# A change to a kernel

A Trainium2 kernel in Tile for eight cores. Each change is traced through the code before it is run; then its result is given, and at the end why.

## The inputs

From the reference program:

~~~python
D_MODEL = 4096
BATCH = 1
SEQ = 256
DEPTH = 1
MEM_LEN = 256
MIX_WIDTH = D_MODEL
DIFF_WIDTH = MIX_WIDTH // 2
FOURIER_WIDTH = MIX_WIDTH // 4
MEM_WIDTH = MIX_WIDTH - DIFF_WIDTH - FOURIER_WIDTH
DIFF_HEAD_DIM = 128
DIFF_HEADS = DIFF_WIDTH // (2 * DIFF_HEAD_DIM)
DIFF_V_DIM = 2 * DIFF_HEAD_DIM
FOURIER_GROUPS = 4
FOURIER_GROUP_DIM = FOURIER_WIDTH // FOURIER_GROUPS
MEM_HEADS = 4
MEM_HEAD_DIM = MEM_WIDTH // MEM_HEADS
Q_BLOCK = 128
RMS_EPS = 1e-6
LAMBDA_STD = 0.1
SPLIT_WIDTHS = (DIFF_WIDTH, DIFF_WIDTH, DIFF_WIDTH, DIFF_WIDTH,
                FOURIER_WIDTH, FOURIER_WIDTH,
                MEM_WIDTH, MEM_WIDTH)
IN_COLS = 4 * DIFF_WIDTH + 2 * FOURIER_WIDTH + 2 * MEM_WIDTH
kernel_name = 'hybrid_diffattn_fnet_memxattn_encoder'
_drawn_inputs = setup_float32
def setup_float32(seed: int = 0) -> dict:
    key = jax.random.key(0)
    ks = jax.random.split(key, 16)
    f32 = jnp.float32
    x = jax.random.normal(ks[0], (BATCH, SEQ, D_MODEL), f32)
    mem = jax.random.normal(ks[1], (BATCH, MEM_LEN, D_MODEL), f32)
    g_in = 1.0 + 0.02 * jax.random.normal(ks[2], (DEPTH, D_MODEL), f32)
    w_in = jax.random.normal(ks[3], (DEPTH, D_MODEL, IN_COLS), f32) * D_MODEL ** -0.5
    g_mem = 1.0 + 0.02 * jax.random.normal(ks[4], (DEPTH, D_MODEL), f32)
    w_mem_k = jax.random.normal(ks[5], (DEPTH, D_MODEL, MEM_WIDTH), f32) * D_MODEL ** -0.5
    w_mem_v = jax.random.normal(ks[6], (DEPTH, D_MODEL, MEM_WIDTH), f32) * D_MODEL ** -0.5
    lam_q1 = LAMBDA_STD * jax.random.normal(ks[7], (DEPTH, DIFF_HEAD_DIM), f32)
    lam_k1 = LAMBDA_STD * jax.random.normal(ks[8], (DEPTH, DIFF_HEAD_DIM), f32)
    lam_q2 = LAMBDA_STD * jax.random.normal(ks[9], (DEPTH, DIFF_HEAD_DIM), f32)
    lam_k2 = LAMBDA_STD * jax.random.normal(ks[10], (DEPTH, DIFF_HEAD_DIM), f32)
    g_subln = 1.0 + 0.02 * jax.random.normal(ks[11], (DEPTH, DIFF_V_DIM), f32)
    w_fourier = jax.random.normal(ks[12], (DEPTH, FOURIER_WIDTH, FOURIER_WIDTH), f32) * FOURIER_WIDTH ** -0.5
    w_out = jax.random.normal(ks[13], (DEPTH, MIX_WIDTH, D_MODEL), f32) * MIX_WIDTH ** -0.5
    g_final = 1.0 + 0.02 * jax.random.normal(ks[14], (D_MODEL,), f32)
    return {'x': x, 'mem': mem, 'g_in': g_in, 'w_in': w_in, 'g_mem': g_mem, 'w_mem_k': w_mem_k,
            'w_mem_v': w_mem_v, 'lam_q1': lam_q1, 'lam_k1': lam_k1, 'lam_q2': lam_q2, 'lam_k2': lam_k2,
            'g_subln': g_subln, 'w_fourier': w_fourier, 'w_out': w_out, 'g_final': g_final}
def setup_float32(seed=0):
    import zlib
    import numpy as np
    out = dict(_drawn_inputs(seed))
    spreads = {}
    factors = {'g_in': 4.2,
     'g_mem': 8.0,
     'lam_k1': 45.6,
     'lam_q2': 5.559,
     'lam_k2': 3.766,
     'g_subln': 30.589,
     'g_final': 7.747,
     'lam_q1': 3.979}
    for name, (base, spread) in spreads.items():
        noise = np.random.default_rng([zlib.crc32(name.encode()), seed]).standard_normal(out[name].shape)
        drawn = base * np.exp(spread * noise) if base else spread * noise
        out[name] = __import__('jax').numpy.asarray(drawn.astype(out[name].dtype))
    for name, factor in factors.items():
        out[name] = (out[name] * factor).astype(out[name].dtype)
    return out
def setup_inputs():
    return {k: jnp.asarray(v).astype(jnp.bfloat16) for k, v in setup_float32(0).items()}
~~~

## The kernel

This version passes the check below.

~~~python
import numpy as np
import concourse.bass as bass
import concourse.tile as tile
from concourse import mybir
from concourse.replica_groups import get_cc_xor_peer_info
F32 = mybir.dt.float32
BF = mybir.dt.bfloat16
HF = mybir.dt.float16
AF = mybir.ActivationFunctionType
ALU = mybir.AluOpType
AX = mybir.AxisListType
ET = mybir.EngineType
GROUPS = [list(range(8))]
D = 4096
S = 256
EPS = 1e-6
SHARD8 = ("core_a", "core_b", "hbm")
def input_shard_spec():
    return {
        "mem": (None, SHARD8, None),
        "g_final": (SHARD8,),
        "w_mem_k": (None, None, SHARD8),
        "w_mem_v": (None, None, SHARD8),
        "w_fourier": (None, None, SHARD8),
        "w_out": (None, None, SHARD8),
    }
def kernel(tc, ins, outs):
    nc = tc.nc
    x, mem = ins["x"][0], ins["mem"][0]
    w_in = ins["w_in"][0]
    out = outs[0][0]
    def const(arr, name):
        return nc.inline_tensor(np.ascontiguousarray(arr), name=name)
    slopes = np.array([2.0 ** (-8.0 * (h + 1) / 8) for h in range(8)], np.float32)
    c_slope = const(np.repeat(-slopes[:, None], 128, axis=1), "c_slope")
    SYNC = mybir.DependencyInfo(mybir.DependencyClass.Sync, mybir.DependencyReason.DATA)
    NOSYNC = mybir.DependencyInfo(mybir.DependencyClass.NoSync, mybir.DependencyReason.DATA)
    queued = []
    def paced(i, depth=None):
        depth = depth or (6 if len(queued) < 45 else 4)
        if queued:
            tc.add_manual_dep(i.ins, queued[-1].name, NOSYNC)
        if len(queued) >= depth:
            tc.add_manual_dep(i.ins, queued[-depth].name, SYNC)
        queued.append(i.ins)
    def gated(i, behind):
        tc.add_manual_dep(i.ins, behind.name, SYNC)
    with (
        tc.tile_pool(name="cst", bufs=1) as cst,
        tc.tile_pool(name="big", bufs=1) as big,
        tc.tile_pool(name="wk", bufs=2) as wk,
        tc.tile_pool(name="ps", bufs=1, space=bass.MemoryType.PSUM) as ps,
        tc.manual_schedule(engines={ET.PE, ET.Activation, ET.DVE}),
    ):
        xraw = big.tile([128, 4, 8, 256], BF, name="xraw", tag="xm")
        xv = x.rearrange("(T t) c -> t T c", t=32)
        def load_x(q, b, eng):
            return eng.dma_start(
                out=xraw[32 * b : 32 * b + 32, q], in_=xv[:, :, q * 1024 + b * 256 : q * 1024 + b * 256 + 256]
            )
        SEG = {"uz": 8192, "q": 0, "k": 2048, "v": 4096, "qz": 10240, "zd": 6144}
        ORDER = ("uz", "q", "k", "v")
        w1t = [big.tile([128, 8320 if q == 1 else 8192], BF, name=f"w1_{q}", tag=f"w1_{q}") for q in range(4)]
        w1 = [t_[:, 0:8192].rearrange("p (s j n) -> p s j n", s=4, j=8) for t_ in w1t]
        xTt = big.tile([128, 8320], BF, name="xT", tag="xT")
        xT = xTt[:, 0:8192].rearrange("p (q j t) -> p q j t", q=4, j=8)
        wq = [big.tile([128, 2, 8, 256], BF, name=f"wq_{q}", tag=f"wq_{q}") for q in range(4)]
        W = {}
        for q in range(4):
            for i, s in enumerate(ORDER):
                W[s, q] = w1[q][:, i]
            W["qz", q] = wq[q][:, 0]
            W["zd", q] = wq[q][:, 1]
        ones_b = cst.tile([128, 128], BF, name="ones_b")
        nc.vector.memset(ones_b[:], 1.0 / 256)
        g1 = cst.tile([128, 4, 8], BF, name="g1")
        load_x(0, 1, nc.scalar)
        load_x(0, 0, nc.sync)
        load_x(0, 3, nc.gpsimd)
        load_x(0, 2, nc.scalar)
        nc.scalar.preload_act_table_set("trig_and_small")
        nc.scalar.dma_start(out=g1[:], in_=ins["g_in"][0].rearrange("(q p jj) -> p q jj", q=4, jj=8))
        pid_sp = nc.sync.partition_id()
        pid_pool = nc.gpsimd.partition_id()
        def load_w2(s, q, j, n):
            return nc.sync.dma_start(
                out=W[s, q][:, j : j + n, :],
                in_=w_in[q * 1024 : (q + 1) * 1024, bass.ds(pid_sp * 256 + SEG[s], 256)].rearrange(
                    "(p jj) n -> p jj n", jj=8
                )[:, j : j + n, :],
            )
        def load_w(s, q, js=(0, 4)):
            for j in js:
                paced(load_w2(s, q, j, 4))
        icol = wk.tile([128, 129], mybir.dt.int32, name="icol", tag="tr", bufs=4)
        irow = wk.tile([128, 2], mybir.dt.int32, name="irow", tag="mx")
        nc.gpsimd.iota(irow[:], pattern=[[1, 2]], base=0, channel_multiplier=2)
        nc.gpsimd.iota(icol[:], pattern=[[1, 129]], base=0, channel_multiplier=0)
        rowf = cst.tile([128, 2], F32, name="rowf")
        ph = wk.tile([128, 2, 2, 129], mybir.dt.int32, name="ph", tag="e")
        npi = cst.tile([128, 1], F32, name="npi")
        fd_h = cst.tile([128, 2, 2, 129], BF, name="fd_h")
        nc.vector.memset(npi[:], -np.pi)
        nc.vector.tensor_copy(rowf[:], irow[:])
        for w in range(2):
            for a in range(2):
                nc.vector.tensor_scalar(ph[:, w, a], icol[:], rowf[:, a : a + 1], (192.0, 0.0)[w], ALU.mult, ALU.add)
        nc.vector.tensor_scalar(ph[:], ph[:], 255, None, ALU.bitwise_and)
        nc.scalar.activation(fd_h[:], ph[:], AF.Sin, bias=npi[:], scale=2 * np.pi / 256)
        idist = wk.tile([128, 2, 256], mybir.dt.int32, name="idist", tag="sc")
        nc.gpsimd.iota(idist[:], pattern=[[128, 2], [-1, 256]], base=0, channel_multiplier=1)
        distt = cst.tile([128, 2, 256], BF, name="distt")
        ident = cst.tile([128, 128], BF, name="ident")
        mask = cst.tile([128, 32], F32, name="mask")
        for j in (0, 2):
            paced(load_w2("uz", 0, j, 2))
        for s in ORDER[1:]:
            load_w(s, 0, (0,))
        for i, s in enumerate(ORDER):
            load_w(s, 0, (4,))
            paced(load_x(1, i, nc.sync))
        load_w("zd", 0)
        for q in (1, 2, 3):
            for i, s in enumerate(ORDER):
                load_w(s, q)
                if q < 3 and i < 2:
                    for b in (2 * i, 2 * i + 1):
                        paced(load_x(q + 1, b, nc.sync))
        mraw = cst.tile([128, 1024], BF, name="mraw")
        gm = cst.tile([128, 32], BF, name="gm")
        for b in range(4):
            gated(nc.gpsimd.dma_start(out=mraw[32 * b : 32 * b + 32, :], in_=mem[:, b * 1024 : b * 1024 + 1024]), queued[20])
        gated(nc.gpsimd.dma_start(out=gm[:], in_=ins["g_mem"][0].rearrange("(p jj) -> p jj", jj=32)), queued[20])
        lamv = cst.tile([1, 4, 128], BF, name="lamv")
        for i, k in enumerate(("lam_q1", "lam_k1", "lam_q2", "lam_k2")):
            gated(nc.gpsimd.dma_start(out=lamv[:, i, :], in_=ins[k][0:1, :]), queued[28])
        slope = cst.tile([128, 1], F32, name="slope")
        gated(nc.gpsimd.dma_start(out=slope[:], in_=c_slope[bass.ds(pid_pool, 1), :].rearrange("o p -> p o")), queued[30])
        gsub = cst.tile([128, 2], BF, name="gsub")
        gated(nc.gpsimd.dma_start(out=gsub[:], in_=ins["g_subln"][0].rearrange("(e p) -> p e", p=128)), queued[35])
        grow = cst.tile([1, 512], BF, name="grow")
        gated(nc.gpsimd.dma_start(out=grow[:], in_=ins["g_final"].rearrange("(o n) -> o n", o=1)), queued[36])
        fd_t = cst.tile([128, 2, 2, 256], BF, name="fd_t")
        gfin = cst.tile([128, 512], BF, name="gfin")
        nc.gpsimd.partition_broadcast(gfin[:], grow[:])
        load_w("zd", 1)
        load_w("zd", 2)
        load_w("qz", 0)
        load_w("zd", 3)
        for q in range(1, 4):
            load_w("qz", q)
        mem_gate = queued[-9]
        wkt = big.tile([128, 2, 32, 128], BF, name="wkt", tag="w1_2")
        wf = cst.tile([128, 4, 2, 128], BF, name="wf")
        for i, k in enumerate(("w_mem_k", "w_mem_v")):
            for r in range(0, 32, 8):
                paced(nc.sync.dma_start(
                    out=wkt[:, i, r : r + 8], in_=ins[k][0].rearrange("(p jj) n -> p jj n", jj=32)[:, r : r + 8, :]
                ))
            if i == 0:
                paced(nc.sync.dma_start(out=wf[:], in_=ins["w_fourier"][0].rearrange("(g p a) n -> p g a n", g=4, a=2)))
        wot = [big.tile([128, 8192 + 128 * q], BF, name=f"wo{q}", tag=("w1_3", "xT")[q]) for q in range(2)]
        wo = [t_[:, 0:8192].rearrange("p (c n) -> p c n", c=16) for t_ in wot]
        def load_wo(q, i, c, a=0, b=4):
            r0 = q * 2048 + i * 512
            paced(nc.sync.dma_start(
                out=wo[q][:, 4 * i + a : 4 * i + b, c * 256 : c * 256 + 256],
                in_=ins["w_out"][0][r0 + a * 128 : r0 + b * 128, c * 256 : c * 256 + 256].rearrange("(c p) n -> p c n", p=128),
            ), (5 if c == 1 and i > 0 else 4) if q == 0 else (6 if i < 2 or b < 4 or a else 5))
        for c in range(2):
            for i in range(4):
                load_wo(0, i, c)
        ones_d = cst.tile([128, 128], BF, name="ones_d")
        nc.vector.memset(ones_d[:], 1.0 / D)
        epst = cst.tile([128, 1], F32, name="epst")
        nc.vector.memset(epst[:], EPS)
        g1f = cst.tile([128, 4, 8], F32, name="g1f")
        def mm(o, l, r, first, last):
            nc.tensor.matmul(o, l, r, start=first, stop=last, skip_group_check=True)
        def psw(shape, name, dt=F32):
            return ps.tile(shape, dt, name=name, tag="w", bufs=3)
        xpart = cst.tile([128, 4, 8], F32, name="xpart")
        def prep_x(q):
            for jj in range(8):
                tr = wk.tile([128, 256], BF, name="tr", tag="tr", bufs=4)
                nc.vector.transpose(
                    tr[:].rearrange("p (T t) -> p T t", t=32),
                    xraw[:, q].rearrange("p T (i jj) -> p T i jj", jj=8)[:, :, :, jj],
                )
                if q == 0 and jj == 0:
                    nc.vector.tensor_copy(g1f[:], g1[:])
                if (q == 0 and jj not in (0, 3, 6)) or (q == 1 and jj % 2):
                    nc.scalar.activation(xT[:, q, jj, :], tr[:], AF.Copy, scale=g1f[:, q, jj : jj + 1])
                else:
                    nc.vector.tensor_scalar(xT[:, q, jj, :], tr[:], g1f[:, q, jj : jj + 1], None, ALU.mult)
        def squares_x(q):
            for T in range(8):
                junk = wk.tile([128, 256], BF, name="junk", tag="junk", bufs=1)
                nc.scalar.activation(junk[:], xraw[:, q, T, :], AF.Square, accum_out=xpart[:, q, T : T + 1])
        def rsqrt(dst, mean, eps=None):
            nc.scalar.activation(dst, mean, AF.Ln, bias=(epst[:] if eps is None else eps))
            nc.scalar.activation(dst, dst, AF.Exp, scale=-0.5)
        TAGS = {"uz": "A0", "q": "A1", "k": "A2", "v": "A3", "zd": "A4", "qz": "A0"}
        acc = {s: ps.tile([128, 2, 256], F32, name=f"{s}p", tag=TAGS[s]) for s in ORDER + ("zd",)}
        def proj(s, q, j0=0, j1=8):
            for jj in range(j0, j1):
                f, l = (q == 0 and jj == 0), (q == 3 and jj == 7)
                xc = xT[:, q, jj, :]
                w = W[s, q][:, jj, :]
                for c in range(2):
                    if s == "v":
                        mm(acc[s][:, c, :], xc[:, c * 128 : c * 128 + 128], w, f and c == 0, l)
                    else:
                        mm(acc[s][:, c, :], w[:, c * 128 : c * 128 + 128], xc, f and c == 0, l)
        warm = psw([128, 128], "warm")
        for i in range(38):
            mm(warm[:], ones_b[:], ones_b[:], True, True)
        prep_x(0)
        for j in (0, 4):
            for s in ORDER:
                proj(s, 0, j, j + 4)
        proj("zd", 0)
        prep_x(1)
        squares_x(0)
        squares_x(1)
        for s in ORDER:
            proj(s, 1)
        prep_x(2)
        squares_x(2)
        prep_x(3)
        squares_x(3)
        for s in ORDER:
            proj(s, 2)
        nc.scalar.activation(distt[:], idist[:], AF.Abs)
        nc.scalar.preload_act_table_set("natural_log_exp_and_others")
        nc.vector.tensor_scalar(ident[:], distt[:, 0, 0:128], 0.0, None, ALU.is_equal)
        nc.vector.tensor_reduce(mask[:], ident[:].rearrange("p (b t) -> p t b", t=32), axis=AX.X, op=ALU.add)
        ps1 = cst.tile([128, 8], F32, name="ps1")
        nc.vector.tensor_reduce(ps1[:], xpart[:].rearrange("p q T -> p T q"), axis=AX.X, op=ALU.add)
        md = wk.tile([128, 8, 32], F32, name="md", tag="md", bufs=1)
        nc.vector.tensor_tensor(
            md[:], ps1[:].unsqueeze(2).to_broadcast([128, 8, 32]), mask[:].unsqueeze(1).to_broadcast([128, 8, 32]), ALU.mult
        )
        mdf = md[:].rearrange("p T t -> p (T t)")
        md2 = cst.tile([128, 2, 256], BF, name="md2")
        nc.scalar.copy(md2[:, 0], mdf)
        nc.vector.tensor_tensor(md2[:, 1], mdf, md2[:, 0], ALU.subtract)
        lp = cst.tile([1, 2, 128], F32, name="lp")
        nc.vector.tensor_tensor(lp[:], lamv[:, 0::2, :], lamv[:, 1::2, :], ALU.mult)
        ls = cst.tile([1, 2], F32, name="ls")
        nc.vector.tensor_reduce(ls[:], lp[:], axis=AX.X, op=ALU.add)
        lsb = cst.tile([128, 2], F32, name="lsb")
        nc.gpsimd.partition_broadcast(lsb[:], ls[:])
        mpart = cst.tile([128, 1], F32, name="mpart")
        mjunk = wk.tile([128, 1024], BF, name="mjunk", tag="sc")
        nc.scalar.activation(mjunk[:], mraw[:], AF.Square, accum_out=mpart[:])
        mtr = cst.tile([128, 32, 32], BF, name="mtr")
        nc.vector.transpose(
            mtr[:], mraw[:].rearrange("p (i jj) -> p jj i", jj=32)
        )
        mmd = cst.tile([128, 32], F32, name="mmd")
        nc.vector.tensor_scalar(mmd[:], mask[:], mpart[:], None, ALU.mult)
        mmd2 = cst.tile([128, 2, 32], BF, name="mmd2")
        nc.vector.tensor_copy(mmd2[:, 0], mmd[:])
        nc.vector.tensor_tensor(mmd2[:, 1], mmd[:], mmd2[:, 0], ALU.subtract)
        mfl = wk.tile([128, 32, 32], F32, name="mfl", tag="mfl", bufs=1)
        nc.vector.tensor_tensor(mfl[:], mtr[:], gm[:].unsqueeze(2).to_broadcast([128, 32, 32]), ALU.mult)
        yall = big.tile([128, 8192], BF, name="yall", tag="xm")
        yd_all = yall[:, 0:4096].rearrange("p (r n) -> p r n", r=8)
        yf_all = yall[:, 4096:6144].rearrange("p (r n) -> p r n", r=8)
        ym_all = yall[:, 6144:8192].rearrange("p (r n) -> p r n", r=8)
        got = big.tile([128, 2, 8, 4, 65], F32, name="got", tag="w1_1")
        nc.gpsimd.memset(got[:], 0.0)
        m_all = big.tile([128, 8, 32, 32], BF, name="m_all", tag="w1_0")
        f_all = big.tile([128, 8, 256], BF, name="f_all")
        fh = big.tile([128, 256], BF, name="fh")
        zf = big.tile([128, 256], BF, name="zf")
        selq = big.tile([128, 2, 256], HF, name="selq")
        selk = big.tile([128, 2, 256], HF, name="selk")
        zm = big.tile([128, 256], HF, name="zm")
        early = tc.collective(
            replica_groups=GROUPS, shared_outs=[m_all[:], f_all[:], fh[:], zf[:], selq[:], selk[:], zm[:], yall[:], got[:]], sems=11
        )
        cc = early.__enter__()
        sent = [0] * 128
        def gather(i, dst, src, gate=None, local=False):
            inc = cc.remote_dma_broadcast_einops(
                dst, src, remote_sem=cc.sems[i], repeat="R p f -> S p R f", local_sem=cc.sems[6] if local else None
            )
            if local:
                for m in range(128):
                    sent[m] += nc.gpsimd.remote_dma_broadcast_local_sem_inc
            if gate is not None:
                tc.add_manual_dep(cc.last_trigger.ins, gate.name, SYNC)
            cc.wait_inc(cc.sems[i], inc, acquire=[dst])
        def route(base, m, r):
            peer = get_cc_xor_peer_info(base + m, m ^ r)
            return peer, peer.peer_dma_mask, bin(peer.peer_dma_mask).count("1")
        def sends(i, plan, only=None, acquire=(), local=False, rounds=1):
            for arm in tc.SwitchCoreId([ET.Pool], n=128):
                m = arm.logical % 8
                base = arm.logical - m
                for r, d, s in plan(m):
                    peer, mask_, n = route(base, m, r)
                    cc.remote_dma(
                        d, s, remote_sem=cc.sems[i], pid=peer.peer_pid, routing_id=peer.peer_routing_id, dma_engine_mask=mask_,
                        local_sem=cc.sems[6] if local else None,
                    )
                    if local:
                        sent[arm.logical] += n
                if rounds and (only is None or m == only):
                    total = rounds * sum(route(base, q, m)[2] for q in range(8) for r, _, _ in plan(q) if r == m)
                    cc.wait_inc(cc.sems[i], total, acquire=list(acquire))
        def drain(sources):
            for arm in tc.SwitchCoreId([ET.Pool], n=128):
                if sent[arm.logical]:
                    cc.wait_inc(cc.sems[6], sent[arm.logical], acquire_for_writing=sources, block_collective=True)
        for c in range(2):
            for i in range(2):
                load_wo(1, i, c)
        xres = cst.tile([128, 2, 512], BF, name="xres")
        def load_res(h, c0, n):
            paced(nc.sync.dma_start(
                out=xres[:, h, c0 : c0 + n], in_=x[h * 128 : h * 128 + 128, bass.ds(pid_sp * 512 + c0, n)]
            ), 6)
        load_wo(1, 2, 0)
        load_wo(1, 3, 0)
        load_wo(1, 2, 1)
        load_res(0, 0, 256)
        load_wo(1, 3, 1, 0, 2)
        load_wo(1, 3, 1, 2, 4)
        load_res(0, 256, 256)
        load_res(1, 0, 512)
        proj("uz", 3)
        pst = psw([128, 258], "pst")
        for i in range(2):
            mm(pst[:, 0:256], ones_d[:], md2[:, i], i == 0, i == 1)
            for h in range(2):
                mm(pst[:, 256 + h : 257 + h], md2[:, i, h * 128 : h * 128 + 128], ones_d[:, 0:1], False, i == 1)
        R = cst.tile([128, 258], F32, name="R")
        rsqrt(R[:], pst[:])
        Rb = R[:, 0:256]
        Rb2 = Rb.unsqueeze(1).to_broadcast([128, 2, 256])
        uz_sb = cst.tile([128, 2, 256], BF, name="uz_sb")
        nc.vector.tensor_tensor(uz_sb[:], acc["uz"][:], Rb2, ALU.mult)
        proj("q", 3)
        q_sb = cst.tile([128, 2, 256], HF, name="q_sb")
        nc.vector.scalar_tensor_tensor(q_sb[:], acc["q"][:], 128.0 ** -0.5, Rb2, ALU.mult, ALU.mult)
        proj("k", 3)
        mst = psw([128, 32], "mst")
        for i in range(2):
            mm(mst[:], ones_d[:], mmd2[:, i], i == 0, i == 1)
        k_sb = cst.tile([128, 2, 256], HF, name="k_sb")
        nc.vector.tensor_tensor(k_sb[:], acc["k"][:], Rb2, ALU.mult)
        lam = cst.tile([128, 4], F32, name="lam")
        lec = cst.tile([128, 2], F32, name="lec")
        nc.scalar.activation(lec[:], lsb[:], AF.Exp)
        nc.vector.scalar_tensor_tensor(lam[:, 0:1], lec[:, 0:1], 0.2, lec[:, 1:2], ALU.add, ALU.subtract)
        nc.vector.tensor_scalar(lam[:, 2:3], lam[:, 0:1], -1.0, None, ALU.mult)
        nc.vector.tensor_tensor(lam[:, 1:2], lam[:, 0:1], lam[:, 2:3], ALU.max)
        nc.vector.tensor_scalar(lam[:, 1:2], lam[:, 1:2], 1.0, None, ALU.add)
        nc.vector.reciprocal(lam[:, 1:2], lam[:, 1:2])
        nc.vector.tensor_tensor(lam[:, 2:3], lam[:, 2:3], lam[:, 1:2], ALU.mult)
        nc.vector.scalar_tensor_tensor(lam[:, 3:4], lam[:, 1:2], EPS, lam[:, 1:2], ALU.mult, ALU.mult)
        gs = cst.tile([128, 2], F32, name="gs")
        nc.vector.tensor_scalar(gs[:], gsub[:], 0.8 * 0.5, None, ALU.mult)
        Rm = cst.tile([128, 32], F32, name="Rm")
        rsqrt(Rm[:], mst[:])
        msnd = cst.tile([128, 32, 32], BF, name="msnd")
        nc.vector.tensor_tensor(msnd[:], mfl[:], Rm[:].unsqueeze(1).to_broadcast([128, 32, 32]), ALU.mult)
        proj("v", 3)
        v_sb = cst.tile([128, 2, 256], BF, name="v_sb")
        for h in range(2):
            nc.scalar.activation(v_sb[:, h, :], acc["v"][:, h, :], AF.Copy, scale=R[:, 256 + h : 257 + h])
        utp = psw([128, 2, 256], "utp", BF)
        for a in range(2):
            for c in range(2):
                nc.tensor.transpose(utp[:, a, c * 128 : c * 128 + 128], uz_sb[:, c, a::2], ident[:])
        u_t = cst.tile([128, 2, 256], BF, name="u_t")
        nc.scalar.copy(u_t[:], utp[:])
        for w, sg in ((0, 1.0), (1, -1.0)):
            nc.scalar.copy(fd_t[:, w, :, 0:129], fd_h[:, w])
            nc.scalar.mul(fd_t[:, w, :, 255:128:-1], fd_h[:, w, :, 1:128], sg)
        proj("zd", 1)
        sps = []
        for h in range(2):
            sp = psw([128, 2, 256], "sp")
            for c in range(2):
                mm(sp[:, c, :], q_sb[:, c, h * 128 : h * 128 + 128], k_sb[:, c, :], c == 0, True)
            sps.append(sp)
        es, sms = [], []
        for h in range(2):
            sc = wk.tile([128, 2, 256], F32, name="sc", tag="sc")
            nc.vector.scalar_tensor_tensor(
                sc[:], distt[:, h, :].unsqueeze(1).to_broadcast([128, 2, 256]), slope[:], sps[h][:], ALU.mult, ALU.add
            )
            mx = wk.tile([128, 2], F32, name="mx", tag="mx")
            nc.vector.tensor_reduce(mx[:], sc[:], axis=AX.X, op=ALU.max, negate=True)
            e = wk.tile([128, 2, 256], F32, name="e", tag="e")
            sm = wk.tile([128, 2], F32, name="sm", tag="sm")
            for c in range(2):
                nc.scalar.activation(e[:, c, :], sc[:, c, :], AF.Exp, bias=mx[:, c : c + 1], accum_out=sm[:, c : c + 1])
            es.append(e)
            sms.append(sm)
        wbs = []
        for h in range(2):
            e, sm = es[h], sms[h]
            nc.vector.reciprocal(sm[:], sm[:])
            nc.vector.tensor_tensor(sm[:], sm[:], lam[:, 1:3], ALU.mult)
            nc.vector.tensor_scalar(e[:, 1, :], e[:, 1, :], sm[:, 1:2], None, ALU.mult)
            wb = wk.tile([128, 256], BF, name="wb", tag="wb")
            nc.vector.scalar_tensor_tensor(wb[:], e[:, 0, :], sm[:, 0:1], e[:, 1, :], ALU.mult, ALU.add)
            wbs.append(wb)
        w_T = cst.tile([128, 2, 256], BF, name="w_T")
        def transposes(h, dst, src):
            tp = psw([128, 2, 128], "tp", BF)
            for kh in range(2):
                nc.tensor.transpose(tp[:, kh, :], src[:, kh * 128 : kh * 128 + 128], ident[:])
            nc.scalar.copy(dst[:, :, h * 128 : h * 128 + 128], tp[:])
        Vp = psw([128, 2, 256], "Vp")
        for m in range(2):
            for w, lo, hi, c0 in ((0, 0, 129, 0), (1, 1, 128, 129)):
                for a in range(2):
                    mm(Vp[:, m, c0 : c0 + hi - lo], u_t[:, a, m::2], fd_h[:, w, a, lo:hi], m + w + a == 0, a == 1)
        V = cst.tile([128, 2, 256], BF, name="V")
        nc.scalar.mul(V[:], Vp[:], 1.0 / 16)
        proj("zd", 2)
        acc["qz"] = ps.tile([128, 2, 256], F32, name="qzp", tag=TAGS["qz"])
        proj("qz", 0)
        transposes(0, w_T, wbs[0])
        Fp = psw([128, 2, 256], "Fp")
        for r in range(2):
            for w, c0, c1 in ((0, 0, 129), (1, 129, 256)):
                for m in range(2):
                    mm(Fp[:, r, c0:c1], fd_t[:, w, m, r::2], V[:, m, c0:c1], r + w + m == 0, m == 1)
        Fs = wk.tile([128, 2, 256], F32, name="Fs", tag="e")
        nc.scalar.mul(Fs[:], Fp[:], 1.0 / 16)
        f_snd = cst.tile([128, 2, 256], BF, name="f_snd")
        nc.vector.tensor_tensor(f_snd[:, :, 1:128], Fs[:, :, 1:128], Fs[:, :, 129:256], ALU.subtract)
        nc.vector.tensor_tensor(f_snd[:, :, 255:128:-1], Fs[:, :, 1:128], Fs[:, :, 129:256], ALU.add)
        nc.vector.tensor_copy(f_snd[:, :, 0:129:128], Fs[:, :, 0:129:128])
        gather(0, m_all[:].rearrange("p r j t -> p r (j t)"), msnd[:].rearrange("p j t -> p (j t)"), mem_gate)
        def f_plan(m):
            if m < 4:
                return [(m + 4 * r, fh[:], f_snd[:, r, :]) for r in range(2)]
            return [(2 * (m - 4) + i, zf[:], uz_sb[:, i, :]) for i in (0, 1)]
        sends(2, f_plan, acquire=[fh[:], zf[:]], local=True)
        proj("zd", 3, 0, 4)
        transposes(1, w_T, wbs[1])
        proj("zd", 3, 4, 8)
        zz = cst.tile([128, 2, 256], F32, name="zz")
        nc.vector.tensor_tensor(zz[:], acc["zd"][:], Rb2, ALU.mult)
        oT = psw([128, 2, 256], "oT")
        for eh in range(2):
            for kh in range(2):
                mm(oT[:, eh, :], v_sb[:, kh, eh * 128 : eh * 128 + 128], w_T[:, kh, :], eh == 0 and kh == 0, kh == 1)
        sq = cst.tile([128, 2, 256], BF, name="sq")
        nc.scalar.activation(sq[:], oT[:], AF.Square)
        og = cst.tile([128, 2, 256], F32, name="og")
        for eh in range(2):
            nc.vector.tensor_scalar(og[:, eh, :], oT[:, eh, :], gs[:, eh : eh + 1], None, ALU.mult)
        proj("qz", 1)
        ssp = psw([128, 256], "ssp")
        for eh in range(2):
            mm(ssp[:], ones_b[:], sq[:, eh, :], eh == 0, eh == 1)
        Ro = cst.tile([128, 256], F32, name="Ro")
        rsqrt(Ro[:], ssp[:], lam[:, 3:4])
        zt = wk.tile([128, 2, 256], F32, name="zt", tag="e")
        nc.scalar.activation(zt[:], zz[:], AF.Tanh, scale=0.5)
        nc.vector.tensor_tensor(og[:], og[:], Ro[:].unsqueeze(1).to_broadcast([128, 2, 256]), ALU.mult)
        nc.vector.scalar_tensor_tensor(zz[:], zt[:], 1.0, zz[:], ALU.add, ALU.mult)
        yd = cst.tile([128, 2, 256], BF, name="yd")
        nc.vector.tensor_tensor(yd[:], og[:], zz[:], ALU.mult)
        gather(1, yd_all[:], yd[:].rearrange("p e t -> p (e t)"), local=True)
        proj("qz", 2)
        proj("qz", 3)
        qz_snd = cst.tile([128, 2, 256], HF, name="qz_snd")
        nc.vector.scalar_tensor_tensor(qz_snd[:], acc["qz"][:], 1.0 / 16.0, Rb2, ALU.mult, ALU.mult)
        def qz_plan(m):
            c = 2 * (m % 4)
            if m < 4:
                return [(c + i, selq[:].rearrange("p e t -> p (e t)"), qz_snd[:].rearrange("p e t -> p (e t)")) for i in (0, 1)]
            return [(c + i, zm[:], qz_snd[:, i, :]) for i in (0, 1)]
        sends(3, qz_plan, acquire=[selq[:], zm[:]], local=True)
        gather(5, f_all[:], fh[:], local=True)
        kmT = ps.tile([128, 256], F32, name="kmT", tag="A1")
        for jj in range(32):
            mm(kmT[:], wkt[:, 0, jj, :], m_all[:, :, jj, :], jj == 0, jj == 31)
        km_snd = cst.tile([128, 256], HF, name="km_snd")
        nc.vector.tensor_copy(km_snd[:], kmT[:])
        sends(4, lambda m: [(m - m % 2 + i, selk[:, m % 2, :], km_snd[:]) for i in (0, 1)], acquire=[selk[:]], local=True)
        vmp = ps.tile([128, 256], F32, name="vmp", tag="A2")
        for jj in range(32):
            mm(vmp[:], wkt[:, 1, jj, :], m_all[:, :, jj, :], jj == 0, jj == 31)
        vmT = cst.tile([128, 256], BF, name="vmT")
        nc.vector.tensor_scalar(vmT[:], vmp[:], 8.0, None, ALU.mult)
        vm = cst.tile([128, 2, 128], BF, name="vm")
        op = [[[ps.tile([128, 256], F32, name=f"op{h}0", tag=("A3", "A4")[h])],
               [ps.tile([128, 128], F32, name=f"op{h}1a", tag=("A0", "A1")[h]),
                ps.tile([128, 128], F32, name="op01b", tag="A2") if h == 0 else None]] for h in range(2)]
        def out_rows(h, c, q, src, r0, r1, off=0, first=False, last=False, part=None):
            for e in range(1 + c) if part is None else (part,):
                n = 256 - 128 * c
                c0 = c * 256 + e * 128
                for r8 in range(r0, r1):
                    mm(op[h][c][e][:], src(r8, h), wo[q][:, off + r8, c0 : c0 + n], first and r8 == r0, last and r8 == r1 - 1)
        def out_d(h, c, r0=0, r1=16):
            def src(i, h):
                return yd_all[:, i // 2, (i % 2) * 256 + h * 128 : (i % 2) * 256 + h * 128 + 128]
            out_rows(h, c, 0, src, r0, r1, first=r0 == 0)
        def out_f(h, c, part=None):
            out_rows(h, c, 1, lambda i, h: yf_all[:, i, h * 128 : h * 128 + 128], 0, 8, part=part)
        def out_m(h, c, r0=0, r1=8, part=None):
            out_rows(h, c, 1, lambda i, h: ym_all[:, i, h * 128 : h * 128 + 128], r0, r1, off=8, last=r1 == 8, part=part)
        yfp = psw([128, 256], "yfp")
        for g in range(4):
            for r in range(2):
                mm(yfp[:], wf[:, g, r, :], f_all[:, g + 4 * r, :], g + r == 0, g + r == 4)
        th = cst.tile([128, 2, 256], F32, name="th")
        sz = cst.tile([128, 2, 256], F32, name="sz")
        nc.scalar.activation(th[:, 0, :], zf[:], AF.Tanh, scale=0.5)
        nc.scalar.activation(th[:, 1, :], zm[:], AF.Tanh, scale=8.0)
        nc.vector.scalar_tensor_tensor(sz[:, 0, :], th[:, 0, :], 1.0, zf[:], ALU.add, ALU.mult)
        nc.vector.scalar_tensor_tensor(sz[:, 1, :], th[:, 1, :], 1.0, zm[:], ALU.add, ALU.mult)
        yf = cst.tile([128, 256], BF, name="yf")
        nc.vector.scalar_tensor_tensor(yf[:], yfp[:], 0.5, sz[:, 0, :], ALU.mult, ALU.mult)
        gather(7, yf_all, yf[:])
        out_d(0, 0, 0, 12)
        smp = []
        for h in range(2):
            sp = psw([128, 256], "smp")
            for r in range(2):
                mm(sp[:], selq[:, r, h * 128 : h * 128 + 128], selk[:, r, :], r == 0, r == 1)
            smp.append(sp)
        out_d(0, 0, 12, 16)
        es, sms, wbs = [], [], []
        for h in range(2):
            mx = wk.tile([128, 1], F32, name="mmx", tag="mx")
            nc.vector.tensor_reduce(mx[:], smp[h][:], axis=AX.X, op=ALU.max, negate=True)
            e = wk.tile([128, 256], F32, name="me", tag="e")
            sm = wk.tile([128, 1], F32, name="msm", tag="sm")
            nc.scalar.activation(e[:], smp[h][:], AF.Exp, bias=mx[:], accum_out=sm[:])
            es.append(e)
            sms.append(sm)
        for h in range(2):
            nc.vector.reciprocal(sms[h][:], sms[h][:])
            wb = wk.tile([128, 256], BF, name="mwb", tag="wb")
            nc.vector.tensor_scalar(wb[:], es[h][:], sms[h][:], None, ALU.mult)
            wbs.append(wb)
        vtp = psw([128, 2, 128], "vtp", BF)
        for kh in range(2):
            nc.tensor.transpose(vtp[:, kh, :], vmT[:, kh * 128 : kh * 128 + 128], ident[:])
        nc.scalar.copy(vm[:], vtp[:])
        out_d(1, 0)
        pmT = cst.tile([128, 2, 256], BF, name="pmT")
        for h in range(2):
            transposes(h, pmT, wbs[h])
        out_d(0, 1, 0, 8)
        omT = psw([128, 256], "omT")
        for kh in range(2):
            mm(omT[:], vm[:, kh, :], pmT[:, kh, :], kh == 0, kh == 1)
        ym = cst.tile([128, 256], BF, name="ym")
        nc.vector.tensor_tensor(ym[:], omT[:], sz[:, 1, :], ALU.mult)
        gather(8, ym_all, ym[:])
        nc.scalar.preload_act_table_set("natural_log_exp_and_others")
        out_d(0, 1, 8, 16)
        op[1][1][1] = psw([128, 128], "op11b")
        out_d(1, 1, 0, 8)
        def total(h):
            tot = wk.tile([128, 1], F32, name="tot", tag="tot")
            nc.vector.tensor_reduce(tot[:], got[:, h, :, :, 64], axis=AX.XY, op=ALU.add)
            rsqrt(tot[:], tot[:])
            return tot
        stores = []
        def store():
            for arm in tc.SwitchCoreId([ET.SP], n=128):
                if arm.logical % 8 == 0:
                    for o, f in stores:
                        nc.sync.dma_start(out=o, in_=f)
        fins = [big.tile([128, 8, 4, 128], BF, name=f"fin{h}", tag=f"wq_{2 + h}") for h in range(2)]
        def finish(h, tot, pieces):
            fin = fins[h]
            ov = out[h * 128 : h * 128 + 128, :].rearrange("p (r c n) -> p r c n", r=8, c=4)
            for a, b, eng in pieces:
                src = got[:, h, a:b, :, 0:64].bitcast(BF)
                if eng == "s":
                    nc.scalar.activation(fin[:, a:b], src, AF.Copy, scale=tot[:])
                else:
                    (nc.vector if eng == "v" else nc.gpsimd).tensor_scalar(fin[:, a:b], src, tot[:], None, ALU.mult)
                stores.append((ov[:, a:b], fin[:, a:b]))
        def chain(h, c, parts=(0,)):
            n = 256 - 128 * c
            blocks = [(0, 2) if c == 0 else (2 + e, 3 + e) for e in parts]
            hss = []
            for e, (b0, b1) in zip(parts, blocks):
                hs = wk.tile([128, 256], F32, name="hs", tag="hs", bufs=3)
                nc.vector.tensor_tensor(hs[:, 0:n], op[h][c][e][:], xres[:, h, b0 * 128 : b1 * 128], ALU.add)
                hss.append(hs)
            for hs, (b0, b1) in zip(hss, blocks):
                snd = got[:, h, 0, b0:b1, :]
                junk = wk.tile([128, 256], BF, name="hjunk", tag="junk", bufs=1)
                nc.scalar.activation(junk[:, 0:n], hs[:, 0:n], AF.Square, scale=1.0 / 64, accum_out=snd[:, 0, 64:65])
                nc.vector.tensor_tensor(
                    snd[:, :, 0:64].bitcast(BF), hs[:, 0:n].rearrange("p (b n) -> p b n", n=128),
                    gfin[:, b0 * 128 : b1 * 128].rearrange("p (b n) -> p b n", n=128), ALU.mult,
                )
        def send_h(h, b0, b1, rounds=0):
            snd = got[:, h, 0, b0:b1, :].rearrange("p b n -> p (b n)")
            sends(9 + h, lambda m: [(0, got[:, h, m, b0:b1, :].rearrange("p b n -> p (b n)"), snd)] if m else [], only=0,
                  acquire=[got[:, h]], local=True, rounds=rounds)
        out_f(0, 0)
        out_f(1, 0)
        out_f(0, 1)
        out_m(0, 0, 0, 4)
        out_d(1, 1, 8, 10)
        out_m(0, 0, 4, 8)
        chain(0, 0)
        send_h(0, 0, 2)
        out_d(1, 1, 10, 12)
        out_m(0, 1, 0, 4)
        out_m(0, 1, 4, 6)
        out_m(0, 1, 6, 8, 0)
        out_m(0, 1, 6, 8, 1)
        chain(0, 1, (0, 1))
        send_h(0, 2, 4, rounds=2)
        out_d(1, 1, 12, 16)
        out_m(1, 0)
        chain(1, 0)
        send_h(1, 0, 2)
        out_f(1, 1, 0)
        out_m(1, 1, part=0)
        tot0 = total(0)
        chain(1, 1, (0,))
        send_h(1, 2, 3)
        out_f(1, 1, 1)
        out_m(1, 1, part=1)
        finish(0, tot0, ((0, 2, "v"), (2, 3, "s")))
        chain(1, 1, (1,))
        send_h(1, 3, 4, rounds=3)
        drain([yd[:], f_snd[:], uz_sb[:], qz_snd[:], fh[:], km_snd[:]])
        finish(0, tot0, ((3, 5, "v"), (5, 6, "s"), (6, 8, "v")))
        early.__exit__(None, None, None)
        finish(1, total(1), ((0, 1, "v"), (1, 3, "v"), (3, 4, "s"), (4, 6, "v"), (6, 8, "v")))
        store()
~~~

## The check

Each version is built for the chip and then run in the instruction-level simulator with its race detector on. The run must end, and the outputs must be finite and agree with the reference within bounds. A version can fail by a data race, a semaphore race, a deadlock, NaN or inf, wrong values, a read of memory that it has not written, or a refusal by the build. The simulator fills memory that was never written with NaN and refuses most reads of bytes that still belong to an earlier tile. Tile gives a tile its slot at its first write; tiles of one tag take their slots in the order in which the code first writes them, while other ready work may be reordered; a deadlock over slots is found when the kernel is built.

## Change 1, to the kernel above

~~~diff
--- before.py
+++ after.py
@@ -569,7 +569,7 @@
         def total(h):
             tot = wk.tile([128, 1], F32, name="tot", tag="tot")
             nc.vector.tensor_reduce(tot[:], got[:, h, :, :, 64], axis=AX.XY, op=ALU.add)
-            rsqrt(tot[:], tot[:])
+            nc.gpsimd.tensor_scalar(tot[:], tot[:], EPS, -0.5, ALU.add, ALU.pow)
             return tot
         stores = []
         def store():
~~~

### Trace

1. The diff has one hunk. In `total(h)`, `rsqrt(tot[:], tot[:])`, which was two ScalarE instructions (Ln with bias `epst`, then Exp with scale -0.5), becomes one GpSimd `tensor_scalar` in place on `tot`, with `EPS, -0.5, ALU.add, ALU.pow`. It touches tag `tot` of pool `wk` (bufs=2, [128,1] F32) and the order of the Pool, ScalarE and VectorE streams. It touches no PSUM bank, no new tile and no semaphore named in the code.

2. Is the arithmetic the same? The old form is exp(-0.5·ln(t + EPS)), since `rsqrt` uses `epst[:]` when `eps is None`, and `nc.vector.memset(epst[:], EPS)` fills it. The new form is (t + EPS)^-0.5, with op0 add and op1 pow. These agree. `chain` squares with `scale=1.0 / 64`, so the sum over 4096 columns is already the mean. No division is lost.

3. Can the base of the power be zero or negative? `got` is cleared by `nc.gpsimd.memset(got[:], 0.0)`. Column 64 then receives sums of squares at blocks 0, 2 and 3, with block 1 left zero. On core 0 all eight r rows are filled. On the other cores only r=0 is filled, which is still positive, and EPS is added. The base is positive everywhere, so no NaN comes from the power.

4. Is the operand legal for GpSimd? `tot` is in `wk`, which has the default SBUF space, so the Trainium skill's PSUM page, which bars GpSimd from PSUM, is satisfied. The data is F32, the shape is [128,1], and both scalars are immediates. `finish` already writes `nc.gpsimd.tensor_scalar(...)` as an alternative, but no piece of this version selects it. Whether Pool's `tensor_scalar` accepts `ALU.pow` is not stated by the Trainium skill. No printed line settles it either, so a refusal stays a residual risk.

5. Who writes and reads `tot`? VectorE `tensor_reduce` writes it, Pool rewrites it, and VectorE and ScalarE read it in `finish` as `tot[:]`. Each is a plain tile access on separate engines, so Tile tracks RAW and WAW and emits the waits. The Pool operation is elementwise, with each core on its own 16 partitions, so the GPSIMD page's warning about one core reading partitions another wrote does not apply. Two calls and two slots: h=0 takes the first and h=1 the second, so neither waits for a release.

6. Can Pool's new wait close a cycle inside one core? Pool order as written is `send_h(0, 2, 4, rounds=2)` with core 0's wait, `send_h(1, 0, 2)`, the new op, `send_h(1, 2, 3)`, `send_h(1, 3, 4, rounds=3)`, then `drain`. VectorE order is fixed: reduce of `total(0)`, `chain(1, 1, (0,))`, `finish` pieces (0,2), `chain(1, 1, (1,))`. The new op needs only the reduce. The reduce needs the acquire of `got[:, 0]`, earlier on Pool. `finish` needs the new op.

7. Could Pool, absent from `manual_schedule(engines={ET.PE, ET.Activation, ET.DVE})`, place the op behind `send_h(1, 3, 4)`? That send needs `chain(1, 1, (1,))`, which follows `finish` on VectorE, which needs the op. Such an order would be circular; a scheduler that issues only ready instructions cannot reach it, because the send is not ready before the op has gone.

8. Does a cycle form across cores? On core 0 the h=1 sends add none, since `sends` carries `if m else []`. Cores 1 to 7 have no `wait_inc` for rounds, since `only=0`. Their new op therefore depends only on local data, and as written `send_h(1, 2, 3)` and `send_h(1, 3, 4)` follow it. Core 0 waits for them and nothing remote waits for core 0 here. Counts in `sent` and `total` do not change, so `drain` and the waits keep their values.

9. For h=1, `total(1)` runs after `early.__exit__`. The reduce reads `got[:, 1]` after core 0's rounds=3 acquire, then Pool, then `finish(1)`, then `store()`. Nothing on Pool follows that would block it.

10. What did removing Ln and Exp take away on ScalarE? The later functions are Square and Copy. `preload_act_table_set("natural_log_exp_and_others")` becomes useless for this tail but harmless; the ScalarE page counts Copy among the fillers of every set. The ScalarE `finish` piece now waits for Pool through `tot` itself.

11. Forecast: the version should pass. The riskiest access is Pool's in-place rewrite of `tot` between VectorE's reduce and its readers, closed by the tracked tile accesses in `finish`. The remaining doubt is a build refusal over `pow` on Pool, then a Pool ordering problem inside the open collective.

Verdict before the run: it passes the check (chance of passing: 80 in 100).

### Result

The version was refused by the build.

~~~text
AssertionError: tensor_scalar on nc.gpsimd: op0=add and op1=pow must each be one of bypass, add, subtract, mult, max, min, is_equal, is_gt, is_ge, is_le, is_lt, the Pool engine's TENSOR_SCALAR op set (neuron-cc: NCC_IXCG966 "Instruction engine check failed (Pool)"; a bit-vector op pair is a Vector-engine-only form there, NCC_IBIR766). not_equal and the bit-vector ops run on nc.vector.tensor_scalar; divide, pow, mod and abs_max on neither engine's tensor_scalar
~~~

## Why change 1 failed

Another version passed the same check. Against the failing version:

~~~diff
--- before.py
+++ after.py
@@ -271,6 +271,9 @@
         ym_all = yall[:, 6144:8192].rearrange("p (r n) -> p r n", r=8)
         got = big.tile([128, 2, 8, 4, 65], F32, name="got", tag="w1_1")
         nc.gpsimd.memset(got[:], 0.0)
+        nc.gpsimd.memset(got[:, :, 0, 1, 64:65], EPS / 8)
+        mhalf = cst.tile([128, 1], F32, name="mhalf")
+        nc.gpsimd.memset(mhalf[:], -0.5)
         m_all = big.tile([128, 8, 32, 32], BF, name="m_all", tag="w1_0")
         f_all = big.tile([128, 8, 256], BF, name="f_all")
         fh = big.tile([128, 256], BF, name="fh")
@@ -569,7 +572,7 @@
         def total(h):
             tot = wk.tile([128, 1], F32, name="tot", tag="tot")
             nc.vector.tensor_reduce(tot[:], got[:, h, :, :, 64], axis=AX.XY, op=ALU.add)
-            nc.gpsimd.tensor_scalar(tot[:], tot[:], EPS, -0.5, ALU.add, ALU.pow)
+            nc.gpsimd.tensor_tensor(tot[:], tot[:], mhalf[:], ALU.pow)
             return tot
         stores = []
         def store():
~~~

The message decides the case. On `nc.gpsimd`, each op of a `tensor_scalar` must be in the Pool engine's TENSOR_SCALAR set: bypass, add, subtract, mult, max, min and five comparisons. Change 1 wrote `nc.gpsimd.tensor_scalar(tot[:], tot[:], EPS, -0.5, ALU.add, ALU.pow)`. Here op0=add is in the set and op1=pow is not, so the assertion fires while the instruction is being built, and nothing is scheduled or simulated. Shapes, memory and data play no part. The message adds that pow runs on neither engine's `tensor_scalar`, so moving the line to VectorE would not have satisfied it either.

The repair cures the refusal by using another instruction form, `nc.gpsimd.tensor_tensor(tot[:], tot[:], mhalf[:], ALU.pow)`, with `mhalf` holding -0.5. That form has no immediate for EPS, so the first hunk moves it into the data. `got[:, :, 0, 1, 64:65]` gets `EPS / 8` after the zero memset. `chain(h, 0)` writes its `accum_out` only to block 0, so block 1 keeps that value, and `send_h(h, 0, 2)` carries it. Core 0 sums eight copies, its own and seven received, which makes EPS. The other cores sum only EPS/8, but `store()` runs only where `arm.logical % 8 == 0`.

On a chip. The build refuses this version, so no program exists and nothing reaches a chip.

The trace in hindsight. The false step is the forecast of step 11. Step 4 asked the deciding question and weighed it too lightly. It wrote that no page or line settles whether Pool's `tensor_scalar` accepts `ALU.pow`, and then left it "a residual risk" while step 11 forecast a pass. The new op was the whole change. The only Pool precedent in the code, the branch in `finish`, uses `ALU.mult` and is never selected, since every piece is "v" or "s". No line of the kernel before the change uses `ALU.pow` on any engine. The kernel forms the root by Ln and Exp, which should have raised the weight of a refusal; certainty needed the builder's op set.

Step 6 is also inaccurate: it has the reduce wait on an acquire "earlier on Pool", and lists core 0's wait in Pool order. Core 0's `cc.wait_inc` here, without `block_collective=True`, executes nothing on Pool; the reduce itself waits through `acquire=[got[:, h]]`. That step 6 finds no cycle survives: the count on `got[:, 0]` comes from the peers' h=0 sends, which stand before the new op in Pool's written order. The arithmetic of steps 2 and 3 holds.

To carry over. When a change moves an operation to another engine, check each ALU op against that engine's set for that exact instruction form; Pool's `tensor_scalar` refuses pow, though the passing version builds pow in Pool's `tensor_tensor`.
